# A change to a kernel

A Trainium2 kernel in Tile for eight cores. Each change is traced through the code before it is run; then its result is given, and at the end why.

## The inputs

From the reference program:

~~~python
D_MODEL = 1024
BATCH = 1
SEQ = 1024
DEPTH = 1
GRID_W = 64
CTX_LEN = 256
HEAD_DIM = 64
ATTN_HEADS = 8
ATTN_KV_HEADS = 2
GQA_GROUP = ATTN_HEADS // ATTN_KV_HEADS
RET_HEADS = 8
ATTN_WIDTH = ATTN_HEADS * HEAD_DIM
KV_WIDTH = ATTN_KV_HEADS * HEAD_DIM
RET_WIDTH = RET_HEADS * HEAD_DIM
MIX_WIDTH = ATTN_WIDTH + RET_WIDTH
IN_PROJ_WIDTH = ATTN_WIDTH + 2 * KV_WIDTH + 4 * RET_WIDTH
SPLITS = (ATTN_WIDTH, ATTN_WIDTH + KV_WIDTH, ATTN_WIDTH + 2 * KV_WIDTH,
          ATTN_WIDTH + 2 * KV_WIDTH + RET_WIDTH, ATTN_WIDTH + 2 * KV_WIDTH + 2 * RET_WIDTH,
          ATTN_WIDTH + 2 * KV_WIDTH + 3 * RET_WIDTH)
FFN_HIDDEN = -(-8 * D_MODEL // (3 * 256)) * 256
N_MOD = 6
QBLOCK = 128
RET_CHUNK = 128
ROPE_BASE = 10000.0
ATTN_SCALE = HEAD_DIM ** -0.5
EPS = 1e-6
kernel_name = 'hybrid_gqa_retention_dit_block'
_drawn_inputs = setup_float32
def setup_float32(seed: int = 0) -> dict:
    key = jax.random.key(0)
    ks = jax.random.split(key, 18)
    D = D_MODEL
    nrm = lambda k, shape: jax.random.normal(k, shape, jnp.float32)
    w = lambda k, shape, fan_in, g=1.0: nrm(k, shape) * (g * fan_in ** -0.5)
    gain = lambda k, shape: 1.0 + 0.05 * nrm(k, shape)
    gammas = 1.0 - 2.0 ** (-5.0 - jnp.arange(RET_HEADS, dtype=jnp.float32))
    base = jnp.log(-jnp.log(gammas))
    return {
        'x': nrm(ks[0], (BATCH, SEQ, D)),
        'c': nrm(ks[1], (BATCH, D)),
        'ctx': nrm(ks[2], (BATCH, CTX_LEN, D)),
        'c_ctx': nrm(ks[3], (D,)),
        'w_mod': w(ks[4], (DEPTH, D, N_MOD * D), D, 0.5),
        'b_mod': 0.02 * nrm(ks[5], (DEPTH, N_MOD * D)),
        'g_pre_mix': gain(ks[6], (DEPTH, D)),
        'g_post_mix': gain(ks[7], (DEPTH, D)),
        'g_pre_ffn': gain(ks[8], (DEPTH, D)),
        'g_post_ffn': gain(ks[9], (DEPTH, D)),
        'w_in': w(ks[10], (DEPTH, D, IN_PROJ_WIDTH), D),
        'q_norm_g': gain(ks[11], (DEPTH, HEAD_DIM)),
        'k_norm_g': gain(ks[12], (DEPTH, HEAD_DIM)),
        'ret_decay_fwd': base + 0.1 * nrm(ks[13], (DEPTH, RET_HEADS)),
        'ret_decay_bwd': base + 0.1 * nrm(ks[14], (DEPTH, RET_HEADS)),
        'w_out': w(ks[15], (DEPTH, MIX_WIDTH, D), MIX_WIDTH),
        'w_ffn_in': w(ks[16], (DEPTH, D, 2 * FFN_HIDDEN), D),
        'w_ffn_out': w(ks[17], (DEPTH, FFN_HIDDEN, D), FFN_HIDDEN),
    }
def setup_float32(seed=0):
    import zlib
    import numpy as np
    out = dict(_drawn_inputs(seed))
    spreads = {}
    factors = {'g_post_mix': 3.746,
     'g_pre_ffn': 2.991,
     'g_post_ffn': 3.8,
     'q_norm_g': 8.0,
     'k_norm_g': 8.0}
    for name, (base, spread) in spreads.items():
        noise = np.random.default_rng([zlib.crc32(name.encode()), seed]).standard_normal(out[name].shape)
        drawn = base * np.exp(spread * noise) if base else spread * noise
        out[name] = __import__('jax').numpy.asarray(drawn.astype(out[name].dtype))
    for name, factor in factors.items():
        out[name] = (out[name] * factor).astype(out[name].dtype)
    return out
def setup_inputs():
    return {k: jnp.asarray(v).astype(jnp.bfloat16) for k, v in setup_float32(0).items()}
~~~

## The kernel

This version passes the check below. Parts that the changes do not touch are left out, as marked.

~~~python
import numpy as np
import concourse.bass as bass
from concourse import mybir
BF = mybir.dt.bfloat16
H16 = mybir.dt.float16
F32 = mybir.dt.float32
ACT = mybir.ActivationFunctionType
OP = mybir.AluOpType
AX = mybir.AxisListType
ET = mybir.EngineType
EPS = 1e-6
D = 1024
HID = 2816
ALL = [list(range(8))]
DEPTH = 3
WBUFS = 19
def input_shard_spec():
    eight = ("core_a", "core_b", "hbm")
    return {
        "x": (None, eight, None),
        "c": (None, eight),
        "c_ctx": (eight,),
        "w_mod": (None, eight, None),
    }
def _tables():
# ... lines 26 to 31 left out
    rope = np.concatenate([c, c, -s, s], axis=1).astype(np.float32)
    p = np.arange(128, dtype=np.float32)
    j, i = np.meshgrid(p, p, indexing="ij")
    posrow = np.concatenate([np.tile(p + 1, (64, 1)), np.tile(128 - p, (64, 1))], axis=0)
    posc = np.stack([127 - p, p, 255 - p, 127 - p, p, 128 + p, p, p], axis=1)
    tab = np.concatenate([np.eye(128), np.maximum(i - j, 0), np.maximum(j - i, 0), posrow, posc], axis=1)
    return rope, tab.astype(ml_dtypes.bfloat16)
def kernel(tc, ins, outs):
    nc = tc.nc
    V, S, G, T = nc.vector, nc.scalar, nc.gpsimd, nc.tensor
# ... lines 42 to 50 left out
    ):
        n = [0]
        def sb(shape, dt, name, tag=None):
            return cp.tile(shape, dt, name=name, tag=tag or name)
        def tmp(shape, dt, tag, bufs=2):
            n[0] += 1
            return kp.tile(shape, dt, name=f"{tag}_{n[0]}", tag=tag, bufs=bufs)
        def psA():
            n[0] += 1
            return pp.tile([128, 1024], F32, name=f"psA{n[0]}", tag="A", bufs=2)
        def psB(shape=(128, 512), dt=F32):
            n[0] += 1
            return pp.tile(list(shape), dt, name=f"psB{n[0]}", tag="B", bufs=4)
        modr = sb([128, 8, 32], F32, "modr")
        modr2 = sb([128, 8, 32], F32, "modr2")
        KX = sb([65, 8, 256], H16, "KX")
        VX = sb([128, 8, 130], BF, "VX")
        KVr = sb([128, 8, 64], BF, "KVr")
# ... lines 69 to 77 left out
        ):
            sems = list(cc.sems)
            def bcast(dst, src, repeat=None, rearrange=None):
                s = sems.pop(0)
                kw = dict(repeat=repeat) if repeat else dict(rearrange=rearrange)
                inc = cc.remote_dma_broadcast_einops(dst, src, remote_sem=s, **kw)
                cc.wait_inc(s, inc, acquire=[dst])
            issued = []
            def wload(dst, src):
                d = nc.sync.dma_start(out=dst, in_=src)
                if len(issued) >= DEPTH:
                    tc.add_manual_dep(
                        d.ins, issued[-DEPTH].ins.name,
                        mybir.DependencyInfo(mybir.DependencyClass.Sync, mybir.DependencyReason.DATA),
                        reason="pace the weight stream")
                issued.append(d)
            def wpiece(src):
                n[0] += 1
                t = wp.tile([128, 2048], BF, name=f"w{n[0]}", tag="w")
                wload(t[:].rearrange("p (k n) -> p k n", k=src.shape[1]) if len(src.shape) == 3 else t[:], src)
                return t
            def wblock(src, c0):
                return [wpiece(src[:, 4 * h:4 * h + 4, c0:c0 + 512]) for h in range(2)]
            wmod = ins["w_mod"][0]
# ... lines 102 to 105 left out
            wm1 = wpiece(wmod[:, 0:2048])
            xt = sb([128, D], BF, "xt")
            nc.sync.dma_start(out=xt[:], in_=ins["x"][0])
            ct = sb([128, 2, D], BF, "ct", tag="s4a")
            nc.sync.dma_start(out=ct[:], in_=ins["ctx"][0].rearrange("(t p) d -> p t d", p=128))
            w_kv = wpiece(win[:, :, 512:768])
            w_qa = wblock(win, 0)
            w_kr = wblock(win, 1280)
            w_vr = wblock(win, 1792)
            w_qr = wblock(win, 768)
            w_gr = wblock(win, 2304)
            wm2 = [wpiece(wmod[:, 2048 * (1 + i):2048 * (2 + i)]) for i in range(2)]
            wo = ins["w_out"][0].rearrange("(k p) n -> p k n", p=128)
            w_o = [wblock(wo, 512 * b) for b in range(2)]
            S.preload_act_table(ACT.Exp)
            tab = sb([128, 520], BF, "tab")
            S.dma_start(out=tab[:], in_=tab_d[:, :])
            dec = sb([128, 18], BF, "dec")
            S.dma_start(out=dec[:, 0:8], in_=ins["ret_decay_fwd"][0].partition_broadcast(128))
            S.dma_start(out=dec[:, 8:16], in_=ins["ret_decay_bwd"][0].partition_broadcast(128))
            vecs = sb([80, 128], BF, "vecs")
            S.dma_start(out=vecs[0:48, :], in_=ins["b_mod"][0].rearrange("(r q) -> r q", q=128))
            for i, g in enumerate(("g_pre_mix", "g_post_mix", "g_pre_ffn", "g_post_ffn")):
                S.dma_start(out=vecs[48 + 8 * i:56 + 8 * i, :], in_=ins[g][0].rearrange("(r q) -> r q", q=128))
            gqk = sb([128, 128], BF, "gqk")
            S.dma_start(out=gqk[:, 0:64], in_=ins["q_norm_g"][0].partition_broadcast(128))
            S.dma_start(out=gqk[:, 64:128], in_=ins["k_norm_g"][0].partition_broadcast(128))
            pid = nc.gpsimd.partition_id()
            G.dma_start(out=dec[:, 16:17], in_=ins["ret_decay_fwd"][0, bass.ds(pid, 1)].partition_broadcast(128))
            G.dma_start(out=dec[:, 17:18], in_=ins["ret_decay_bwd"][0, bass.ds(pid, 1)].partition_broadcast(128))
            ropet = sb([128, 128], F32, "ropet")
            G.dma_start(out=ropet[:], in_=rope_d[bass.ds(pid * 128, 128), :])
            w_own = sb([128, 8, 128], BF, "w_own")
            G.dma_start(out=w_own[:, :, 0:64], in_=win[:, :, bass.ds(pid * 64 + 1280, 64)])
            G.dma_start(out=w_own[:, :, 64:128], in_=win[:, :, bass.ds(pid * 64 + 1792, 64)])
            KC = sb([65, 2, 256], H16, "KC")
            vpay = sb([128, 2, 65], BF, "vpay")
            VC = sb([128, 2, 2, 65], BF, "VC")
# ... lines 144 to 150 left out
            identh = sb([128, 128], H16, "identh")
            def rstd(ss, width):
                r = tmp([128, width], F32, f"rstd{width}", bufs=4)
                m = tmp([128, width], F32, f"ms{width}", bufs=4)
                V.tensor_scalar(m[:], ss, EPS, None, OP.add)
                G.tensor_tensor(r[:], m[:], mhalf[:, 0:width], OP.pow)
                return r
            def sumsq(src, s):
                junk = tmp([128, D], BF, "junk", bufs=1)
                S.activation(junk[:, 0:src.shape[-1]], src, ACT.Square, scale=1.0 / 32, accum_out=s)
            cth = sb([128, 2], F32, "cth")
            csil = sb([128, 2], BF, "csil")
# ... lines 163 to 165 left out
            V.scalar_tensor_tensor(csil[:], cth[:], 1.0, cf[:], OP.add, OP.mult)
            psm = psB([128, 16, 2])
            for b in range(16):
                T.matmul(psm[:, b, :], wm1[:, b * 128:(b + 1) * 128], csil[:], start=(b == 0), stop=True, skip_group_check=True)
            mod1 = sb([128, 32], F32, "mod1")
            V.tensor_copy(mod1[:], psm[:].rearrange("p a b -> p (a b)"))
            bcast(modr[:], mod1[:], repeat="R p f -> S p R f")
            V.tensor_copy(identh[:], ident)
            def xhat_T(src, dst, evac):
                s = tmp([128, 1], F32, "ss", bufs=4)
                sumsq(src, s[:])
                r = rstd(s[:], 1)
                xh = tmp([128, D], H16, "xh", bufs=2)
                V.tensor_scalar(xh[:], src, r[:], None, OP.mult)
                pt = psB([128, 8, 128], H16)
                for k in range(8):
                    T.transpose(pt[:, k, :], xh[:, k * 128:(k + 1) * 128], identh[:])
                evac(dst, pt[:])
            xhT = sb([128, 8, 128], H16, "xhT", tag="s2a")
            chT = sb([128, 8, 2, 128], H16, "chT", tag="s4b")
            vcopy = lambda d, s: V.tensor_copy(d, s)
            acopy = lambda d, s: S.activation(d, s, ACT.Copy)
            xhat_T(xt[:], xhT[:], vcopy)
            lg = sb([128, 18], F32, "lg")
            S.activation(lg[:], dec[:], ACT.Exp)
            V.tensor_scalar(lg[:], lg[:], -1.0, None, OP.mult)
            posc = sb([128, 8], F32, "posc")
            V.tensor_copy(posc[:], tab[:, 512:520])
            ptv = psB([128, 80], BF)
            T.transpose(ptv[:], vecs[0:80, :], tab[0:80, 0:80])
            vT = sb([128, 80], F32, "vT")
            V.tensor_copy(vT[:], ptv[:])
            xhat_T(ct[:, 0, :], chT[:, :, 0, :], acopy)
            xhat_T(ct[:, 1, :], chT[:, :, 1, :], acopy)
            Cq, Sq, Ck, Sk = (sb([128, 64], H16, f"rt{i}") for i in range(4))
            V.tensor_scalar(gqk[:, 0:64], gqk[:, 0:64], 0.125, None, OP.mult)
            for (Ct, St, o) in ((Ck, Sk, 64), (Cq, Sq, 0)):
                V.tensor_tensor(Ct[:], ropet[:, 0:64], gqk[:, o:o + 64], OP.mult)
                V.tensor_tensor(St[:, 0:32], ropet[:, 64:96], gqk[:, o + 32:o + 64], OP.mult)
                V.tensor_tensor(St[:, 32:64], ropet[:, 96:128], gqk[:, o:o + 32], OP.mult)
            ropeb = sb([128, 2, 128], BF, "ropeb")
            V.tensor_copy(ropeb[:, 0, :], ropet[:])
            V.tensor_scalar(ropeb[:, 1, :], ropet[:], 0.125, None, OP.mult)
            gkh = sb([128, 64], H16, "gkh")
            V.tensor_copy(gkh[:], gqk[:, 64:128])
            lgcol = sb([128, 8], F32, "lgcol")
            V.tensor_copy(lgcol[0:64, :], lg[0:64, 0:8])
            V.tensor_copy(lgcol[64:128, :], lg[64:128, 8:16])
            m1 = sb([128, 2, 8, 2], F32, "m1")
            V.tensor_reduce(m1[:].rearrange("p a k v -> p (a k v)"), modr[:].rearrange("p r f -> p f r"), AX.X, OP.add)
            V.tensor_tensor(m1[:].rearrange("p a k v -> p (a k) v"), m1[:].rearrange("p a k v -> p (a k) v"),
                            vT[:, 0:16].unsqueeze(2).to_broadcast([128, 16, 2]), OP.add)
            Am = sb([128, 8, 2], F32, "Am")
            V.scalar_tensor_tensor(Am[:], m1[:, 1], 1.0, vT[:, 48:56].unsqueeze(2).to_broadcast([128, 8, 2]), OP.add, OP.mult)
            hT = sb([128, 8, 128], H16, "hT", tag="s2b")
            hcT = sb([128, 8, 256], H16, "hcT", tag="s4c")
# ... lines 222 to 231 left out
            for k in range(8):
                if k % 2 == 0:
                    V.tensor_scalar(hT[:, k, :], xhT[:, k, :], Am[:, k, 0:1], m1[:, 0, k, 0:1], OP.mult, OP.add)
                else:
                    S.activation(hT[:, k, :], xhT[:, k, :], ACT.Identity, scale=Am[:, k, 0:1], bias=m1[:, 0, k, 0:1])
            for k in range(8):
                S.activation(hcT[:, k, :], chT[:, k].rearrange("p t q -> p (t q)"), ACT.Identity,
                             scale=Am[:, k, 1:2], bias=m1[:, 0, k, 1:2])
            V.tensor_scalar(wc[:], wc[:], 0.125, None, OP.mult)
            wkx = sb([128, 8, 2, 64], BF, "wkx", tag="s2d")
            def proj(w, ncol, lhs=None):
                ps = psB([128, ncol])
                for k in range(8):
                    if len(w) == 2:
                        r = w[k // 4][:, (k % 4) * 512:(k % 4) * 512 + 512]
                    else:
                        r = w[0][:, k * 256:(k + 1) * 256]
                    T.matmul(ps[:], hT[:, k, :] if lhs is None else lhs(k), r, start=(k == 0), stop=(k == 7))
                return ps
            def heads(ap):
                return ap.rearrange("p (h e) -> p h e", e=64)
            def squares(ps, H):
                sq = tmp([128, H, 64], F32, f"sq{H}", bufs=1 if H > 2 else 3)
                S.activation(sq[:], ps, ACT.Square, scale=0.125)
                return sq
            def head_ss(sq, H):
                ss = tmp([128, H], F32, f"ssh{H}", bufs=4)
                V.tensor_reduce(ss[:], sq[:], AX.X, OP.add)
                return ss
            def rope(dst, src, Ct, St, H, dt, tag, E=V):
                t1 = tmp([128, H, 64], dt, f"{tag}1", bufs=1)
                t2 = tmp([128, H, 64], dt, f"{tag}2", bufs=1)
                E.tensor_tensor(t1[:], src, Ct.unsqueeze(1).to_broadcast([128, H, 64]), OP.mult)
                for h in range(2):
                    E.tensor_tensor(t2[:, :, 32 * h:32 * h + 32], src[:, :, 32 - 32 * h:64 - 32 * h],
                                    St[:, 32 * h:32 * h + 32].unsqueeze(1).to_broadcast([128, H, 32]), OP.mult)
                E.tensor_tensor(dst, t1[:], t2[:], OP.add)
            pk = proj([w_kv], 256)
            sq = squares(heads(pk[:, 0:128]), 2)
            kraw = tmp([128, 2, 64], H16, "kraw")
            S.activation(kraw[:], heads(pk[:, 0:128]), ACT.Copy)
            S.activation(vpay[:, :, 0:64], heads(pk[:, 128:256]), ACT.Copy)
            ss = head_ss(sq, 2)
            r = rstd(ss[:], 2)
            bcast(VX[:], vpay[:].rearrange("p a b -> p (a b)"), repeat="R p f -> S p R f")
            krope = tmp([128, 2, 64], H16, "krope")
            rope(krope[:], kraw[:], Ck[:], Sk[:], 2, H16, "rk")
            kn = tmp([128, 2, 64], H16, "kn")
            V.tensor_tensor(kn[:], krope[:], r[:].unsqueeze(2).to_broadcast([128, 2, 64]), OP.mult)
            pq = proj(w_qa, 512)
            sqq = squares(heads(pq[:]), 8)
            qraw = tmp([128, 8, 64], H16, "qraw", bufs=1)
            S.activation(qraw[:], heads(pq[:]), ACT.Copy)
            pt = psB([64, 2, 128], H16)
            for h in range(2):
                T.transpose(pt[:, h, :], kn[:, h, :], identh[:])
# ... lines 288 to 292 left out
            qrope = tmp([128, 8, 64], H16, "qrope", bufs=1)
            rope(qrope[:], qraw[:], Cq[:], Sq[:], 8, H16, "rq")
            kcs = []
            for t in range(2):
                pc = proj([w_kv], 256, lambda k, t=t: hcT[:, k, t * 128:(t + 1) * 128])
                kcs.append((pc, squares(heads(pc[:, 0:128]), 2)))
                if t == 0:
                    qn = tmp([128, 8, 64], H16, "qn", bufs=1)
                    for h in range(8):
                        S.activation(qn[:, h, :], qrope[:, h, :], ACT.Copy, scale=rq[:, h:h + 1])
                S.activation(VC[:, t, :, 0:64], heads(pc[:, 128:256]), ACT.Copy)
            knc = []
            for t in range(2):
# ... lines 306 to 313 left out
            QT = sb([65, 8, 128], H16, "QT")
# ... lines 315 to 326 left out
            krr = sb([128, 8, 64], BF, "krr")
            G.tensor_copy(wkx[:], wk[:].unsqueeze(3).to_broadcast([128, 8, 2, 64]))
            rope(krr[:], krw[:], ropeb[:, 1, 0:64], ropeb[:, 1, 64:128], 8, BF, "rr")
            kd = sb([128, 8, 2, 64], BF, "kd", tag="s2c")
# ... lines 331 to 334 left out
            mxn = sb([128, 8], H16, "mxn")
            def score_x(h):
                ps = psA()
                for b in range(2):
                    T.matmul(ps[:, 512 * b:512 * b + 512], QT[0:64, h, :], KXv[0:64, 4 * b:4 * b + 4, h // 4, :], start=True, stop=True)
                V.tensor_reduce(mxx[:, h:h + 1], ps[:], AX.X, OP.max)
            def score_c(h2):
                ps = psB([128, 2, 256])
                for u in range(2):
                    h = 2 * h2 + u
                    T.matmul(ps[:, u, :], QT[0:64, h, :], KC[0:64, h // 4, :], start=(u == 0), stop=True, skip_group_check=True)
                V.tensor_reduce(mxc[:, 2 * h2:2 * h2 + 2], ps[:], AX.X, OP.max)
            def max_row(kv):
                hs = slice(4 * kv, 4 * kv + 4)
                V.tensor_tensor(mxx[:, hs], mxx[:, hs], mxc[:, hs], OP.max)
                V.tensor_scalar(mxn[:, hs], mxx[:, hs], -1.0, None, OP.mult)
                pm = psB([128, 4, 128])
                for u in range(4):
                    T.matmul(pm[64:65, u, :], mxn[:, 4 * kv + u:4 * kv + u + 1], identh[:], start=(u == 0), stop=True, skip_group_check=True)
                S.activation(QT[64:65, hs, :], pm[64:65], ACT.Copy)
            mixT = sb([128, 8, 128], BF, "mixT")
            att = sb([128, 8, 64], BF, "att")
            def attend(kv, fill=()):
                hs = slice(4 * kv, 4 * kv + 4)
                po = psB([128, 4, 65])
                fill = dict(fill)
                pts = {}
                for kt in range(11):
                    if kt < 10:
                        ps = psB([128, 512])
                        kl = KC[:, kv, kt * 128:(kt + 1) * 128] if kt < 2 else KXv[:, kt - 2, kv, :]
                        T.matmul(ps[:], kl, QT[:, hs, :], start=True, stop=True)
                        PT = tmp([128, 4, 128], BF, "PT", bufs=4)
                        S.activation(PT[:], ps[:].rearrange("p (h q) -> p h q", h=4), ACT.Exp)
                        pts[kt] = PT
                    if kt in fill:
                        fill[kt]()
                    if kt > 0:
                        j = kt - 1
                        vv = VC[:, j, kv, :] if j < 2 else VX[:, j - 2, 65 * kv:65 * kv + 65]
                        for u in range(4):
                            T.matmul(po[:, u, :], pts[j][:, u, :], vv, start=(j == 0 and u == 0), stop=(j == 9), skip_group_check=True)
                return po
            def att_norm(kv, po):
                hs = slice(4 * kv, 4 * kv + 4)
                rs = tmp([128, 4, 1], F32, "rs")
                V.reciprocal(rs[:], po[:, :, 64:65])
                V.tensor_tensor(att[:, hs, :], po[:, :, 0:64], rs[:].to_broadcast([128, 4, 64]), OP.mult)
                pt = psB([128, 2, 128], BF)
                for j in range(2):
                    T.transpose(pt[:, j, :], att[:, 4 * kv + 2 * j:4 * kv + 2 * j + 2, :].rearrange("p a b -> p (a b)"), ident)
                S.activation(mixT[:, 2 * kv:2 * kv + 2, :], pt[:], ACT.Copy)
            score_x(0)
            score_x(1)
            pvr = proj(w_vr, 512)
            vrw = tmp([128, 8, 64], BF, "vrw", bufs=1)
            vsum = tmp([128, 8], F32, "vsum", bufs=1)
            S.activation(vrw[:], heads(pvr[:]), ACT.Copy)
            vr = sb([128, 8, 64], BF, "vr")
            vt = tmp([128, 8, 64], F32, "sl")
            G.tensor_tensor(vt[:, :, 0:32], vrw[:, :, 0:32], vrw[:, :, 32:64], OP.add)
            for w in (16, 8, 4, 2, 1):
                G.tensor_tensor(vt[:, :, 0:w], vt[:, :, 0:w], vt[:, :, w:2 * w], OP.add)
            G.tensor_scalar(vsum[:], vt[:, :, 0], 1.0 / 64, None, OP.mult)
            G.tensor_tensor(vr[:], vrw[:], vsum[:].unsqueeze(2).to_broadcast([128, 8, 64]), OP.subtract)
            score_x(2)
            score_x(3)
            score_c(0)
            score_c(1)
            max_row(0)
            pkv = psB([128, 8, 64])
            for h in range(8):
                T.matmul(pkv[:, h, :], kd[:, h].rearrange("p a b -> p (a b)"), vr[:, h, :], start=(h == 0), stop=True, skip_group_check=True)
            kvs = sb([128, 8, 64], BF, "kvs")
            S.activation(kvs[:], pkv[:], ACT.Copy)
            bcast(KVr[:], kvs[:], rearrange="R p S f -> S p R f")
            score_x(4)
            score_x(5)
            st0 = psB([128, 64])
            kdc = sb([128, 2, 2, 64], BF, "kdc")
            vrc = sb([128, 2, 64], BF, "vrc")
            vcs = sb([128, 2], F32, "vcs")
            stf = sb([128, 8, 64], F32, "stf", tag="s2e")
            stb = sb([128, 8, 64], BF, "stb")
            def own_state():
                for t in range(2):
                    po = psB([128, 128])
                    for k in range(8):
                        T.matmul(po[:], hcT[:, k, t * 128:(t + 1) * 128], w_own[:, k, :], start=(k == 0), stop=(k == 7))
                    for d in range(2):
                        S.activation(kdc[:, t, d, :], po[:, 0:64], ACT.Copy, scale=wc[:, d, t:t + 1])
                    V.tensor_reduce(vcs[:, t:t + 1], po[:, 64:128], AX.X, OP.add)
                    V.tensor_scalar(vcs[:, t:t + 1], vcs[:, t:t + 1], 1.0 / 64, None, OP.mult)
                    V.tensor_scalar(vrc[:, t, :], po[:, 64:128], vcs[:, t:t + 1], None, OP.subtract)
                for t in range(2):
                    T.matmul(st0[:], kdc[:, t].rearrange("p a b -> p (a b)"), vrc[:, t, :], start=(t == 0), stop=(t == 1))
                V.tensor_copy(stf[0:64, 0, :], st0[0:64, :])
                V.tensor_copy(stf[64:128, 7, :], st0[64:128, :])
            own_state()
            po0 = attend(0)
            score_x(6)
            for c in range(7):
                V.scalar_tensor_tensor(stf[0:64, c + 1, :], stf[0:64, c, :], gam[0:64, :], KVr[0:64, c, :], OP.mult, OP.add)
                b = 7 - c
                V.scalar_tensor_tensor(stf[64:128, b - 1, :], stf[64:128, b, :], gam[64:128, :], KVr[64:128, b, :], OP.mult, OP.add)
            G.tensor_copy(stb[:], stf[:])
            bcast(STr[:], stb[:], rearrange="R p S f -> S p R f")
            score_x(7)
            score_c(2)
            score_c(3)
            max_row(1)
            pqr = proj(w_qr, 512)
            qrw = tmp([128, 8, 64], BF, "krw", bufs=1)
            S.activation(qrw[:], heads(pqr[:]), ACT.Copy)
            qrr = sb([128, 8, 64], BF, "qrr")
            rope(qrr[:], qrw[:], ropeb[:, 0, 0:64], ropeb[:, 0, 64:128], 8, BF, "rr", E=G)
            E1 = tmp([128, 8, 128], BF, "xh", bufs=2)
            E2 = tmp([128, 8, 128], BF, "xh", bufs=2)
            dcT = sb([128, 8, 128], BF, "dcT")
            mask = sb([128, 8, 128], BF, "mask")
            for h in range(8):
                S.activation(E1[:, h, :], tab[:, 128:256], ACT.Exp, scale=lg[:, h:h + 1])
                S.activation(E2[:, h, :], tab[:, 256:384], ACT.Exp, scale=lg[:, 8 + h:9 + h])
                S.activation(dcT[:, h, :], tab[:, 384:512], ACT.Exp, scale=lgcol[:, h:h + 1])
            G.tensor_tensor(mask[:], E1[:], E2[:], OP.mult)
            G.tensor_tensor(mask[:], mask[:], ident.unsqueeze(1).to_broadcast([128, 8, 128]), OP.add)
            po1 = attend(1)
            att_norm(0, po0)
            pg = proj(w_gr, 512)
            th = tmp([128, 512], F32, "sl")
            gs = sb([128, 512], F32, "gs")
            S.activation(th[:], pg[:], ACT.Tanh, scale=0.5)
            V.scalar_tensor_tensor(gs[:], th[:], 1.0, pg[:], OP.add, OP.mult)
            pt = psB([128, 4, 128], BF)
            for j in range(4):
                T.transpose(pt[:, j, :], krr[:, 2 * j:2 * j + 2, :].rearrange("p a b -> p (a b)"), ident)
            kT = sb([128, 4, 128], BF, "kTr")
            S.activation(kT[:], pt[:], ACT.Copy)
            pt = psB([128, 8, 128], BF)
            qq = sb([128, 8, 2, 64], BF, "qq", tag="s2c")
            G.tensor_copy(qq[:], qrr[:].unsqueeze(2).to_broadcast([128, 8, 2, 64]))
            for h in range(8):
                T.transpose(pt[:, h, :], qq[:, h].rearrange("p a b -> p (a b)"), ident)
            qT = sb([128, 8, 128], BF, "qTr", tag="s2d")
            S.activation(qT[:], pt[:], ACT.Copy)
            qdT = sb([128, 8, 128], BF, "qdT")
            V.tensor_tensor(qdT[:], qT[:], dcT[:], OP.mult)
            inn = sb([128, 2, 4, 128], BF, "inn")
            for par in range(2):
                pi = psB([128, 4, 128])
                rows = slice(64 * par, 64 * par + 64)
                for j in range(4):
                    T.matmul(pi[:, j, :], kT[rows, j, :], qT[rows, 2 * j + par, :], start=(j == 0), stop=True, skip_group_check=True)
                V.tensor_tensor(inn[:, par], pi[:], mask[:].rearrange("p (j t) q -> p t j q", t=2)[:, par], OP.mult)
            att_norm(1, po1)
            pr = psB([128, 8, 64])
            for h in range(8):
                T.matmul(pr[:, h, :], inn[:, h % 2, h // 2, :], vr[:, h, :], start=(h == 0), stop=False, skip_group_check=True)
            for h in range(8):
                T.matmul(pr[:, h, :], qdT[:, h, :], STr[:, h, :], start=False, stop=True, skip_group_check=True)
# ... lines 495 to 497 left out
            gsr = sb([128, 8, 64], F32, "gsr", tag="s2e")
            V.scalar_tensor_tensor(gsr[:], heads(gs[:]), 0.5, r[:].unsqueeze(2).to_broadcast([128, 8, 64]), OP.mult, OP.mult)
            retb = sb([128, 512], BF, "retb")
            V.tensor_tensor(heads(retb[:]), pr[:], gsr[:], OP.mult)
            psm = psB([128, 32])
            for b in range(32):
                T.matmul(psm[:, b:b + 1], wm2[b // 16][:, (b % 16) * 128:(b % 16) * 128 + 128], csil[:, 0:1], start=(b == 0), stop=True, skip_group_check=True)
            mod2 = sb([128, 32], F32, "mod2")
            S.activation(mod2[:], psm[:], ACT.Copy)
            bcast(modr2[:], mod2[:], repeat="R p f -> S p R f")
            pm = psA()
            def out_half(half, b):
                for k4 in range(4):
                    T.matmul(pm[:, 512 * b:512 * b + 512], mixT[:, 4 * half + k4, :], w_o[b][half][:, 512 * k4:512 * k4 + 512],
                             start=(half == 0 and k4 == 0), stop=(half == 1 and k4 == 3))
# ... lines 513 to 531 left out
            for g in range(2):
# ... lines 533 to 541 left out
                Grow.append(t)
            def rstd2(pair):
                r = tmp([128, 1], F32, "rstd1", bufs=4)
                m = tmp([128, 1], F32, "ms1", bufs=4)
                V.scalar_tensor_tensor(m[:], pair[:, 0:1], EPS, pair[:, 1:2], OP.add, OP.add)
                G.tensor_tensor(r[:], m[:], mhalf[:, 0:1], OP.pow)
                return r
# ... lines 549 to 552 left out
            for b in range(2):
                cs = slice(512 * b, 512 * b + 512)
                V.scalar_tensor_tensor(nres[:, cs], pm[:, cs], r[:], Grow[0][:, cs], OP.mult, OP.mult)
                V.tensor_tensor(xn[:, cs], nres[:, cs], xt[:, cs], OP.add)
                sumsq(xn[:, cs], fss[:, b:b + 1])
            r = rstd2(fss)
            xh = tmp([128, D], H16, "xh", bufs=2)
            V.tensor_scalar(xh[:, 0:512], xn[:, 0:512], r[:], None, OP.mult)
            S.activation(xh[:, 512:1024], xn[:, 512:1024], ACT.Copy, scale=r[:])
            pt = psB([128, 8, 128], H16)
            for k in range(8):
                T.transpose(pt[:, k, :], xh[:, k * 128:(k + 1) * 128], identh[:])
# ... lines 565 to 614 left out
~~~

## The check

Each version is built for the chip and then run in the instruction-level simulator with its race detector on. The run must end, and the outputs must be finite and agree with the reference within bounds. A version can fail by a data race, a semaphore race, a deadlock, NaN or inf, wrong values, a read of memory that it has not written, or a refusal by the build. The simulator fills memory that was never written with NaN and refuses most reads of bytes that still belong to an earlier tile. Tile gives a tile its slot at its first write; tiles of one tag take their slots in the order in which the code first writes them, while other ready work may be reordered; a deadlock over slots is found when the kernel is built.

## Change 1, to the kernel above

~~~diff
--- before.py
+++ after.py
@@ -13,7 +13,7 @@
 HID = 2816
 ALL = [list(range(8))]
 DEPTH = 3
-WBUFS = 19
+WBUFS = 18
 def input_shard_spec():
     eight = ("core_a", "core_b", "hbm")
     return {
@@ -83,6 +83,9 @@
                 inc = cc.remote_dma_broadcast_einops(dst, src, remote_sem=s, **kw)
                 cc.wait_inc(s, inc, acquire=[dst])
             issued = []
+            gates = []
+            def dep(d, on, why):
+                tc.add_manual_dep(d, on, mybir.DependencyInfo(mybir.DependencyClass.Sync, mybir.DependencyReason.DATA), reason=why)
             def wload(dst, src):
                 d = nc.sync.dma_start(out=dst, in_=src)
                 if len(issued) >= DEPTH:
@@ -108,36 +111,22 @@
             nc.sync.dma_start(out=xt[:], in_=ins["x"][0])
             ct = sb([128, 2, D], BF, "ct", tag="s4a")
             nc.sync.dma_start(out=ct[:], in_=ins["ctx"][0].rearrange("(t p) d -> p t d", p=128))
-            w_kv = wpiece(win[:, :, 512:768])
-            w_qa = wblock(win, 0)
-            w_kr = wblock(win, 1280)
-            w_vr = wblock(win, 1792)
-            w_qr = wblock(win, 768)
-            w_gr = wblock(win, 2304)
-            wm2 = [wpiece(wmod[:, 2048 * (1 + i):2048 * (2 + i)]) for i in range(2)]
-            wo = ins["w_out"][0].rearrange("(k p) n -> p k n", p=128)
-            w_o = [wblock(wo, 512 * b) for b in range(2)]
+            vecs = sb([80, 128], BF, "vecs")
+            nc.sync.dma_start(out=vecs[0:48, :], in_=ins["b_mod"][0].rearrange("(r q) -> r q", q=128))
+            for i, g in enumerate(("g_pre_mix", "g_post_mix", "g_pre_ffn", "g_post_ffn")):
+                nc.sync.dma_start(out=vecs[48 + 8 * i:56 + 8 * i, :], in_=ins[g][0].rearrange("(r q) -> r q", q=128))
             S.preload_act_table(ACT.Exp)
             tab = sb([128, 520], BF, "tab")
             S.dma_start(out=tab[:], in_=tab_d[:, :])
             dec = sb([128, 18], BF, "dec")
             S.dma_start(out=dec[:, 0:8], in_=ins["ret_decay_fwd"][0].partition_broadcast(128))
             S.dma_start(out=dec[:, 8:16], in_=ins["ret_decay_bwd"][0].partition_broadcast(128))
-            vecs = sb([80, 128], BF, "vecs")
-            S.dma_start(out=vecs[0:48, :], in_=ins["b_mod"][0].rearrange("(r q) -> r q", q=128))
-            for i, g in enumerate(("g_pre_mix", "g_post_mix", "g_pre_ffn", "g_post_ffn")):
-                S.dma_start(out=vecs[48 + 8 * i:56 + 8 * i, :], in_=ins[g][0].rearrange("(r q) -> r q", q=128))
             gqk = sb([128, 128], BF, "gqk")
-            S.dma_start(out=gqk[:, 0:64], in_=ins["q_norm_g"][0].partition_broadcast(128))
-            S.dma_start(out=gqk[:, 64:128], in_=ins["k_norm_g"][0].partition_broadcast(128))
             pid = nc.gpsimd.partition_id()
             G.dma_start(out=dec[:, 16:17], in_=ins["ret_decay_fwd"][0, bass.ds(pid, 1)].partition_broadcast(128))
             G.dma_start(out=dec[:, 17:18], in_=ins["ret_decay_bwd"][0, bass.ds(pid, 1)].partition_broadcast(128))
             ropet = sb([128, 128], F32, "ropet")
             G.dma_start(out=ropet[:], in_=rope_d[bass.ds(pid * 128, 128), :])
-            w_own = sb([128, 8, 128], BF, "w_own")
-            G.dma_start(out=w_own[:, :, 0:64], in_=win[:, :, bass.ds(pid * 64 + 1280, 64)])
-            G.dma_start(out=w_own[:, :, 64:128], in_=win[:, :, bass.ds(pid * 64 + 1792, 64)])
             KC = sb([65, 2, 256], H16, "KC")
             vpay = sb([128, 2, 65], BF, "vpay")
             VC = sb([128, 2, 2, 65], BF, "VC")
@@ -168,46 +157,57 @@
             for b in range(16):
                 T.matmul(psm[:, b, :], wm1[:, b * 128:(b + 1) * 128], csil[:], start=(b == 0), stop=True, skip_group_check=True)
             mod1 = sb([128, 32], F32, "mod1")
-            V.tensor_copy(mod1[:], psm[:].rearrange("p a b -> p (a b)"))
+            gate = V.tensor_copy(mod1[:], psm[:].rearrange("p a b -> p (a b)"))
+            V.tensor_copy(identh[:], ident)
             bcast(modr[:], mod1[:], repeat="R p f -> S p R f")
-            V.tensor_copy(identh[:], ident)
-            def xhat_T(src, dst, evac):
+            n[0] += 1
+            w_kv = [wp.tile([128, 2048], BF, name=f"w{n[0]}", tag="w")]
+            for hf in range(2):
+                wload(w_kv[0][:, 1024 * hf:1024 * hf + 1024].rearrange("p (k n) -> p k n", k=4), win[:, 4 * hf:4 * hf + 4, 512:768])
+                dep(issued[-1].ins, gate.ins.name, "after the mod exchange")
+            nc.sync.dma_start(out=gqk[:, 64:128], in_=ins["k_norm_g"][0].partition_broadcast(128))
+            nc.sync.dma_start(out=gqk[:, 0:64], in_=ins["q_norm_g"][0].partition_broadcast(128))
+            w_qa = wblock(win, 0)
+            w_kr = wblock(win, 1280)
+            w_vr = wblock(win, 1792)
+            w_own = sb([128, 8, 128], BF, "w_own")
+            w_qr = wblock(win, 768)
+            w_gr = wblock(win, 2304)
+            wm2 = [wpiece(wmod[:, 2048 * (1 + i):2048 * (2 + i)]) for i in range(2)]
+            wo = ins["w_out"][0].rearrange("(k p) n -> p k n", p=128)
+            w_o = [wblock(wo, 512 * b) for b in range(2)]
+            def xhat(src):
                 s = tmp([128, 1], F32, "ss", bufs=4)
                 sumsq(src, s[:])
                 r = rstd(s[:], 1)
-                xh = tmp([128, D], H16, "xh", bufs=2)
+                xh = tmp([128, D], H16, "xh", bufs=3)
                 V.tensor_scalar(xh[:], src, r[:], None, OP.mult)
+                return xh
+            def transposes(xh):
                 pt = psB([128, 8, 128], H16)
                 for k in range(8):
                     T.transpose(pt[:, k, :], xh[:, k * 128:(k + 1) * 128], identh[:])
-                evac(dst, pt[:])
+                return pt
             xhT = sb([128, 8, 128], H16, "xhT", tag="s2a")
             chT = sb([128, 8, 2, 128], H16, "chT", tag="s4b")
-            vcopy = lambda d, s: V.tensor_copy(d, s)
-            acopy = lambda d, s: S.activation(d, s, ACT.Copy)
-            xhat_T(xt[:], xhT[:], vcopy)
+            xh = xhat(xt[:])
             lg = sb([128, 18], F32, "lg")
             S.activation(lg[:], dec[:], ACT.Exp)
-            V.tensor_scalar(lg[:], lg[:], -1.0, None, OP.mult)
-            posc = sb([128, 8], F32, "posc")
-            V.tensor_copy(posc[:], tab[:, 512:520])
+            ch = [xhat(ct[:, t, :]) for t in range(2)]
+            G.dma_start(out=w_own[:, :, 0:64], in_=win[:, :, bass.ds(pid * 64 + 1280, 64)])
+            G.dma_start(out=w_own[:, :, 64:128], in_=win[:, :, bass.ds(pid * 64 + 1792, 64)])
+            pt = transposes(xh)
+            V.tensor_copy(xhT[:], pt[:])
+            for t in range(2):
+                pt = transposes(ch[t])
+                S.activation(chT[:, :, t, :], pt[:], ACT.Copy)
             ptv = psB([128, 80], BF)
             T.transpose(ptv[:], vecs[0:80, :], tab[0:80, 0:80])
             vT = sb([128, 80], F32, "vT")
             V.tensor_copy(vT[:], ptv[:])
-            xhat_T(ct[:, 0, :], chT[:, :, 0, :], acopy)
-            xhat_T(ct[:, 1, :], chT[:, :, 1, :], acopy)
-            Cq, Sq, Ck, Sk = (sb([128, 64], H16, f"rt{i}") for i in range(4))
-            V.tensor_scalar(gqk[:, 0:64], gqk[:, 0:64], 0.125, None, OP.mult)
-            for (Ct, St, o) in ((Ck, Sk, 64), (Cq, Sq, 0)):
-                V.tensor_tensor(Ct[:], ropet[:, 0:64], gqk[:, o:o + 64], OP.mult)
-                V.tensor_tensor(St[:, 0:32], ropet[:, 64:96], gqk[:, o + 32:o + 64], OP.mult)
-                V.tensor_tensor(St[:, 32:64], ropet[:, 96:128], gqk[:, o:o + 32], OP.mult)
-            ropeb = sb([128, 2, 128], BF, "ropeb")
-            V.tensor_copy(ropeb[:, 0, :], ropet[:])
-            V.tensor_scalar(ropeb[:, 1, :], ropet[:], 0.125, None, OP.mult)
-            gkh = sb([128, 64], H16, "gkh")
-            V.tensor_copy(gkh[:], gqk[:, 64:128])
+            V.tensor_scalar(lg[:], lg[:], -1.0, None, OP.mult)
+            posc = sb([128, 8], F32, "posc")
+            V.tensor_copy(posc[:], tab[:, 512:520])
             lgcol = sb([128, 8], F32, "lgcol")
             V.tensor_copy(lgcol[0:64, :], lg[0:64, 0:8])
             V.tensor_copy(lgcol[64:128, :], lg[64:128, 8:16])
@@ -234,9 +234,17 @@
                     V.tensor_scalar(hT[:, k, :], xhT[:, k, :], Am[:, k, 0:1], m1[:, 0, k, 0:1], OP.mult, OP.add)
                 else:
                     S.activation(hT[:, k, :], xhT[:, k, :], ACT.Identity, scale=Am[:, k, 0:1], bias=m1[:, 0, k, 0:1])
-            for k in range(8):
-                S.activation(hcT[:, k, :], chT[:, k].rearrange("p t q -> p (t q)"), ACT.Identity,
-                             scale=Am[:, k, 1:2], bias=m1[:, 0, k, 1:2])
+            Cq, Sq, Ck, Sk = (sb([128, 64], H16, f"rt{i}") for i in range(4))
+            V.tensor_scalar(gqk[:, 0:64], gqk[:, 0:64], 0.125, None, OP.mult)
+            for (Ct, St, o) in ((Ck, Sk, 64), (Cq, Sq, 0)):
+                V.tensor_tensor(Ct[:], ropet[:, 0:64], gqk[:, o:o + 64], OP.mult)
+                V.tensor_tensor(St[:, 0:32], ropet[:, 64:96], gqk[:, o + 32:o + 64], OP.mult)
+                V.tensor_tensor(St[:, 32:64], ropet[:, 96:128], gqk[:, o:o + 32], OP.mult)
+            ropeb = sb([128, 2, 128], BF, "ropeb")
+            V.tensor_copy(ropeb[:, 0, :], ropet[:])
+            V.tensor_scalar(ropeb[:, 1, :], ropet[:], 0.125, None, OP.mult)
+            gkh = sb([128, 64], H16, "gkh")
+            V.tensor_copy(gkh[:], gqk[:, 64:128])
             V.tensor_scalar(wc[:], wc[:], 0.125, None, OP.mult)
             wkx = sb([128, 8, 2, 64], BF, "wkx", tag="s2d")
             def proj(w, ncol, lhs=None):
@@ -266,11 +274,19 @@
                     E.tensor_tensor(t2[:, :, 32 * h:32 * h + 32], src[:, :, 32 - 32 * h:64 - 32 * h],
                                     St[:, 32 * h:32 * h + 32].unsqueeze(1).to_broadcast([128, H, 32]), OP.mult)
                 E.tensor_tensor(dst, t1[:], t2[:], OP.add)
-            pk = proj([w_kv], 256)
+            def context_h(ks, E):
+                for k in ks:
+                    src = chT[:, k].rearrange("p t q -> p (t q)")
+                    if E is S:
+                        S.activation(hcT[:, k, :], src, ACT.Identity, scale=Am[:, k, 1:2], bias=m1[:, 0, k, 1:2])
+                    else:
+                        E.tensor_scalar(hcT[:, k, :], src, Am[:, k, 1:2], m1[:, 0, k, 1:2], OP.mult, OP.add)
+            pk = proj(w_kv, 256)
             sq = squares(heads(pk[:, 0:128]), 2)
             kraw = tmp([128, 2, 64], H16, "kraw")
             S.activation(kraw[:], heads(pk[:, 0:128]), ACT.Copy)
             S.activation(vpay[:, :, 0:64], heads(pk[:, 128:256]), ACT.Copy)
+            context_h((0, 1, 2), G)
             ss = head_ss(sq, 2)
             r = rstd(ss[:], 2)
             bcast(VX[:], vpay[:].rearrange("p a b -> p (a b)"), repeat="R p f -> S p R f")
@@ -278,6 +294,8 @@
             rope(krope[:], kraw[:], Ck[:], Sk[:], 2, H16, "rk")
             kn = tmp([128, 2, 64], H16, "kn")
             V.tensor_tensor(kn[:], krope[:], r[:].unsqueeze(2).to_broadcast([128, 2, 64]), OP.mult)
+            context_h((3, 4), S)
+            context_h((5, 6, 7), V)
             pq = proj(w_qa, 512)
             sqq = squares(heads(pq[:]), 8)
             qraw = tmp([128, 8, 64], H16, "qraw", bufs=1)
@@ -294,12 +312,11 @@
             rope(qrope[:], qraw[:], Cq[:], Sq[:], 8, H16, "rq")
             kcs = []
             for t in range(2):
-                pc = proj([w_kv], 256, lambda k, t=t: hcT[:, k, t * 128:(t + 1) * 128])
+                pc = proj(w_kv, 256, lambda k, t=t: hcT[:, k, t * 128:(t + 1) * 128])
                 kcs.append((pc, squares(heads(pc[:, 0:128]), 2)))
                 if t == 0:
                     qn = tmp([128, 8, 64], H16, "qn", bufs=1)
-                    for h in range(8):
-                        S.activation(qn[:, h, :], qrope[:, h, :], ACT.Copy, scale=rq[:, h:h + 1])
+                    V.tensor_tensor(qn[:], qrope[:], rq[:].unsqueeze(2).to_broadcast([128, 8, 64]), OP.mult)
                 S.activation(VC[:, t, :, 0:64], heads(pc[:, 128:256]), ACT.Copy)
             knc = []
             for t in range(2):
@@ -384,6 +401,10 @@
                 for j in range(2):
                     T.transpose(pt[:, j, :], att[:, 4 * kv + 2 * j:4 * kv + 2 * j + 2, :].rearrange("p a b -> p (a b)"), ident)
                 S.activation(mixT[:, 2 * kv:2 * kv + 2, :], pt[:], ACT.Copy)
+            E1 = tmp([128, 8, 128], BF, "xh", bufs=3)
+            E2 = tmp([128, 8, 128], BF, "xh", bufs=3)
+            dcT = sb([128, 8, 128], BF, "dcT")
+            mask = sb([128, 8, 128], BF, "mask")
             score_x(0)
             score_x(1)
             pvr = proj(w_vr, 512)
@@ -397,19 +418,6 @@
                 G.tensor_tensor(vt[:, :, 0:w], vt[:, :, 0:w], vt[:, :, w:2 * w], OP.add)
             G.tensor_scalar(vsum[:], vt[:, :, 0], 1.0 / 64, None, OP.mult)
             G.tensor_tensor(vr[:], vrw[:], vsum[:].unsqueeze(2).to_broadcast([128, 8, 64]), OP.subtract)
-            score_x(2)
-            score_x(3)
-            score_c(0)
-            score_c(1)
-            max_row(0)
-            pkv = psB([128, 8, 64])
-            for h in range(8):
-                T.matmul(pkv[:, h, :], kd[:, h].rearrange("p a b -> p (a b)"), vr[:, h, :], start=(h == 0), stop=True, skip_group_check=True)
-            kvs = sb([128, 8, 64], BF, "kvs")
-            S.activation(kvs[:], pkv[:], ACT.Copy)
-            bcast(KVr[:], kvs[:], rearrange="R p S f -> S p R f")
-            score_x(4)
-            score_x(5)
             st0 = psB([128, 64])
             kdc = sb([128, 2, 2, 64], BF, "kdc")
             vrc = sb([128, 2, 64], BF, "vrc")
@@ -431,61 +439,76 @@
                 V.tensor_copy(stf[0:64, 0, :], st0[0:64, :])
                 V.tensor_copy(stf[64:128, 7, :], st0[64:128, :])
             own_state()
-            po0 = attend(0)
-            score_x(6)
+            for h in range(8):
+                S.activation(E1[:, h, :], tab[:, 128:256], ACT.Exp, scale=lg[:, h:h + 1])
+                S.activation(E2[:, h, :], tab[:, 256:384], ACT.Exp, scale=lg[:, 8 + h:9 + h])
+                S.activation(dcT[:, h, :], tab[:, 384:512], ACT.Exp, scale=lgcol[:, h:h + 1])
+            score_x(2)
+            score_x(3)
+            score_c(0)
+            score_c(1)
+            pkv = psB([128, 8, 64])
+            for h in range(8):
+                T.matmul(pkv[:, h, :], kd[:, h].rearrange("p a b -> p (a b)"), vr[:, h, :], start=(h == 0), stop=True, skip_group_check=True)
+            kvs = sb([128, 8, 64], BF, "kvs")
+            S.activation(kvs[:], pkv[:], ACT.Copy)
+            bcast(KVr[:], kvs[:], rearrange="R p S f -> S p R f")
+            max_row(0)
+            score_x(4)
+            score_x(5)
+            qrr = sb([128, 8, 64], BF, "qrr")
+            qq = sb([128, 8, 2, 64], BF, "qq", tag="s2c")
+            kT = sb([128, 4, 128], BF, "kTr")
+            qT = sb([128, 8, 128], BF, "qTr", tag="s2d")
+            qdT = sb([128, 8, 128], BF, "qdT")
+            inn = sb([128, 2, 4, 128], BF, "inn")
+            mod2 = sb([128, 32], F32, "mod2")
+            def ret_q():
+                pqr = proj(w_qr, 512)
+                qrw = tmp([128, 8, 64], BF, "krw", bufs=1)
+                S.activation(qrw[:], heads(pqr[:]), ACT.Copy)
+                rope(qrr[:], qrw[:], ropeb[:, 0, 0:64], ropeb[:, 0, 64:128], 8, BF, "rr", E=G)
+                G.tensor_copy(qq[:], qrr[:].unsqueeze(2).to_broadcast([128, 8, 2, 64]))
+            def mod_2():
+                psm = psB([128, 32])
+                for b in range(32):
+                    T.matmul(psm[:, b:b + 1], wm2[b // 16][:, (b % 16) * 128:(b % 16) * 128 + 128], csil[:, 0:1], start=(b == 0), stop=True, skip_group_check=True)
+                S.activation(mod2[:], psm[:], ACT.Copy)
+            po0 = attend(0, {2: lambda: score_x(6), 4: ret_q, 5: lambda: score_x(7), 7: lambda: score_c(2), 9: lambda: score_c(3)})
+            G.tensor_tensor(mask[:], E1[:], E2[:], OP.mult)
+            G.tensor_tensor(mask[:], mask[:], ident.unsqueeze(1).to_broadcast([128, 8, 128]), OP.add)
+            mod_2()
+            max_row(1)
             for c in range(7):
                 V.scalar_tensor_tensor(stf[0:64, c + 1, :], stf[0:64, c, :], gam[0:64, :], KVr[0:64, c, :], OP.mult, OP.add)
                 b = 7 - c
                 V.scalar_tensor_tensor(stf[64:128, b - 1, :], stf[64:128, b, :], gam[64:128, :], KVr[64:128, b, :], OP.mult, OP.add)
             G.tensor_copy(stb[:], stf[:])
             bcast(STr[:], stb[:], rearrange="R p S f -> S p R f")
-            score_x(7)
-            score_c(2)
-            score_c(3)
-            max_row(1)
-            pqr = proj(w_qr, 512)
-            qrw = tmp([128, 8, 64], BF, "krw", bufs=1)
-            S.activation(qrw[:], heads(pqr[:]), ACT.Copy)
-            qrr = sb([128, 8, 64], BF, "qrr")
-            rope(qrr[:], qrw[:], ropeb[:, 0, 0:64], ropeb[:, 0, 64:128], 8, BF, "rr", E=G)
-            E1 = tmp([128, 8, 128], BF, "xh", bufs=2)
-            E2 = tmp([128, 8, 128], BF, "xh", bufs=2)
-            dcT = sb([128, 8, 128], BF, "dcT")
-            mask = sb([128, 8, 128], BF, "mask")
-            for h in range(8):
-                S.activation(E1[:, h, :], tab[:, 128:256], ACT.Exp, scale=lg[:, h:h + 1])
-                S.activation(E2[:, h, :], tab[:, 256:384], ACT.Exp, scale=lg[:, 8 + h:9 + h])
-                S.activation(dcT[:, h, :], tab[:, 384:512], ACT.Exp, scale=lgcol[:, h:h + 1])
-            G.tensor_tensor(mask[:], E1[:], E2[:], OP.mult)
-            G.tensor_tensor(mask[:], mask[:], ident.unsqueeze(1).to_broadcast([128, 8, 128]), OP.add)
-            po1 = attend(1)
-            att_norm(0, po0)
+            bcast(modr2[:], mod2[:], repeat="R p f -> S p R f")
             pg = proj(w_gr, 512)
             th = tmp([128, 512], F32, "sl")
             gs = sb([128, 512], F32, "gs")
-            S.activation(th[:], pg[:], ACT.Tanh, scale=0.5)
-            V.scalar_tensor_tensor(gs[:], th[:], 1.0, pg[:], OP.add, OP.mult)
-            pt = psB([128, 4, 128], BF)
-            for j in range(4):
-                T.transpose(pt[:, j, :], krr[:, 2 * j:2 * j + 2, :].rearrange("p a b -> p (a b)"), ident)
-            kT = sb([128, 4, 128], BF, "kTr")
-            S.activation(kT[:], pt[:], ACT.Copy)
-            pt = psB([128, 8, 128], BF)
-            qq = sb([128, 8, 2, 64], BF, "qq", tag="s2c")
-            G.tensor_copy(qq[:], qrr[:].unsqueeze(2).to_broadcast([128, 8, 2, 64]))
-            for h in range(8):
-                T.transpose(pt[:, h, :], qq[:, h].rearrange("p a b -> p (a b)"), ident)
-            qT = sb([128, 8, 128], BF, "qTr", tag="s2d")
-            S.activation(qT[:], pt[:], ACT.Copy)
-            qdT = sb([128, 8, 128], BF, "qdT")
-            V.tensor_tensor(qdT[:], qT[:], dcT[:], OP.mult)
-            inn = sb([128, 2, 4, 128], BF, "inn")
-            for par in range(2):
+            def ret_k():
+                S.activation(th[:], pg[:], ACT.Tanh, scale=0.5)
+                V.scalar_tensor_tensor(gs[:], th[:], 1.0, pg[:], OP.add, OP.mult)
+                pt = psB([128, 4, 128], BF)
+                for j in range(4):
+                    T.transpose(pt[:, j, :], krr[:, 2 * j:2 * j + 2, :].rearrange("p a b -> p (a b)"), ident)
+                S.activation(kT[:], pt[:], ACT.Copy)
+            def ret_qt():
+                pt = psB([128, 8, 128], BF)
+                for h in range(8):
+                    T.transpose(pt[:, h, :], qq[:, h].rearrange("p a b -> p (a b)"), ident)
+                S.activation(qT[:], pt[:], ACT.Copy)
+                V.tensor_tensor(qdT[:], qT[:], dcT[:], OP.mult)
+            def inner(par):
                 pi = psB([128, 4, 128])
                 rows = slice(64 * par, 64 * par + 64)
                 for j in range(4):
                     T.matmul(pi[:, j, :], kT[rows, j, :], qT[rows, 2 * j + par, :], start=(j == 0), stop=True, skip_group_check=True)
                 V.tensor_tensor(inn[:, par], pi[:], mask[:].rearrange("p (j t) q -> p t j q", t=2)[:, par], OP.mult)
+            po1 = attend(1, {1: lambda: att_norm(0, po0), 2: ret_k, 4: ret_qt, 6: lambda: inner(0), 8: lambda: inner(1)})
             att_norm(1, po1)
             pr = psB([128, 8, 64])
             for h in range(8):
@@ -499,12 +522,6 @@
             V.scalar_tensor_tensor(gsr[:], heads(gs[:]), 0.5, r[:].unsqueeze(2).to_broadcast([128, 8, 64]), OP.mult, OP.mult)
             retb = sb([128, 512], BF, "retb")
             V.tensor_tensor(heads(retb[:]), pr[:], gsr[:], OP.mult)
-            psm = psB([128, 32])
-            for b in range(32):
-                T.matmul(psm[:, b:b + 1], wm2[b // 16][:, (b % 16) * 128:(b % 16) * 128 + 128], csil[:, 0:1], start=(b == 0), stop=True, skip_group_check=True)
-            mod2 = sb([128, 32], F32, "mod2")
-            S.activation(mod2[:], psm[:], ACT.Copy)
-            bcast(modr2[:], mod2[:], repeat="R p f -> S p R f")
             pm = psA()
             def out_half(half, b):
                 for k4 in range(4):
~~~

### Trace

1. The diff, in order.
 - `WBUFS` 19 to 18.
 - `gates` and `dep` are added.
 - `vecs` DMAs move to the sync queue. The weight loads move after the mod exchange. `w_kv` becomes a one-element list loaded in two halves, each with a dep on `gate`. `gqk` loads follow it on sync.
 - `xhat_T` splits into `xhat` and `transposes`. Tag `xh` gets 3 buffers.
 - Rope tables move after `hT`.
 - `hcT` is filled by `context_h` on Pool, ScalarE and VectorE.
 - `qn` becomes one VectorE multiply.
 - `E1`/`E2`/`dcT` and `own_state` move earlier.
 - `attend` now receives fills: scores, `ret_q`, `att_norm(0)`, `ret_k`, `ret_qt`, `inner`.
 - `mod_2` and the `modr2` broadcast move earlier.

2. Weight slots. Printed pieces before the FFN: `wm1` 1, `w_kv` 1, then `w_qa`, `w_kr`, `w_vr`, `w_qr`, `w_gr` 2 each (10), `wm2` 2, `w_o` 4, total 18. All 18 fit in 18 slots with no release needed. A nineteenth piece takes a released slot, first that of `wm1`, whose only printed readers are the 16 `psm` matmuls. FFN loads are in left-out lines that the change does not touch. No early piece waits on a late one.

3. Can the gate stall the sync queue for ever? `gate` copies `psm`, which needs `wm1` and `csil`. `wm1` is issued before the gated load, and nothing printed between the gated load and `csil` feeds `csil`. The load of `c` is in left-out, unaltered lines. `vecs`, `xt` and `ct` are also ahead of the gate. `gqk` sits behind it, and its readers now come after `hT`. No cycle.

4. `w_kv` halves. hf=0 fills columns 0:1024 as k=4, n=256 from `win[:, 0:4, 512:768]`; hf=1 fills 1024:2048 from k 4 to 7. `proj` reads `w[0][:, k*256:(k+1)*256]`: k=0 at 0, k=4 at 1024, k=7 at 1792:2048. `len(w)` is 1, so that branch is taken. All bytes are written first.

5. Moved reads. `lg` is exponentiated, then negated after the transposes, still ahead of `lgcol`. `posc` and `vT` stay before the `m1` work. `gqk`, `Cq`..`Sk`, `ropeb` and `gkh` stand before the first printed `rope`. `w_own` gets its tile before its two Pool DMAs, and `own_state` reads it later. `identh` is written before the transposes. Each name is bound before use in the printed code.

6. `xh` tag. First writes: x, ctx0, ctx1, `E1`, `E2`, then the FFN `xh`. The three early tiles take three slots; `E1` needs x's transposes done, which are earlier PE work. `E1` and `E2` end at the Pool `mask` multiply, before the FFN `xh`. The FFN line still says `tmp([128, D], H16, "xh", bufs=2)` while the others say 3. Does the disagreement matter? With three slots nothing waits oddly. With two, ctx1 waits for x's transposes, which need only `identh` and a B slot, so there is no cycle either. Whether the builder rejects differing counts is not shown; this stays a residual risk. Space: one more `xh` is 2048 bytes per partition, one fewer weight slot saves 4096, so the sum falls.

7. `context_h`. Pool takes k 0,1,2, ScalarE 3,4, VectorE 5,6,7: all eight k, once each. `src` is 2×128=256 columns, matching `hcT[:, k, :]`. Operands `chT`, `Am`, `m1` and `hcT` are all SBUF, so the Pool ban on PSUM is not touched. The scalars are fp32 [128,1]. All three writers precede the context `proj` and `own_state`, and Tile's tracked tile accesses add the cross-engine waits. `Am*x+m1` equals the Identity form.

8. `qn`. `rq` was indexed `rq[:, h:h+1]`, h 0 to 7, so it has eight columns; `unsqueeze(2)` and broadcast give [128,8,64]. Same product per head. The writes cover all of `qn`.

9. PSUM. Tag A: two tiles of 4096 bytes, four banks; tag B four banks. Accumulation: the Trainium skill's PSUM page says a starting matmul clears bits over its whole bank in the quadrants it writes. `po` starts only at j=0,u=0; fills use other tiles in other banks, so `score_x(6)` or `ret_q` in between cannot clear `po`'s bits.

10. B slots in `attend(0)`. First writes: ps0, ps1, po0, ps2, ps3, ps4, `pqr`, and so on to ps7, `score_c(2)`, ps9, `score_c(3)`. po0 is the only long hold, leaving three; each ps ends at its Exp, `pqr` at the `qrw` copy, score tiles at a max reduce. None of those readers needs a later B tile.

11. B slots in `attend(1)`. Held on entry: po0 and `pg`. ps0 and ps1 make four. `att_norm(0)` at kt=1 needs a slot for `pt`: exp of ps0 or the po0 reads free one. Those po0 reads sit on VectorE behind the `stf` chain, which waits for `KVr` from all cores; every core sends it before `attend(0)`. po1 then takes another freed slot. At kt=2, ps2 enters, then `ret_k` reads `pg`. Live after that: po1, ps, one fill tile. At kt=6 and 8 `pi` ends at a VectorE multiply. The last trip kt=10 has no ps and drains j=9. No cycle appears.

12. Score and max order. `max_row(0)` follows `score_x(0..3)` and `score_c(0),(1)`. `max_row(1)` follows `score_x(4),(5)` and, inside `attend(0)`, keys 2, 5, 7, 9: heads 6, 7 and pairs 2, 3. All eight columns exist. Row 64 of `QT[:, 4:8]` is written before `attend(1)`, and `attend(0)` reads only heads 0 to 3.

13. Shared tags. `qq` reuses `s2c` after `kd`; `kd`'s last printed read, `pkv`, precedes `attend(0)`. `qT` follows `wkx` in `s2d`; `gsr` follows `stf` in `s2e` after the `stb` copy. `qrw` follows the retention `krw`, with `rr` scratch passing from VectorE to Pool by slot release. Each predecessor's readers are earlier.

14. Broadcasts. Printed order of `sems.pop(0)`: `modr`, `VX`, `KVr`, `STr`, `modr2`, same before and after, with left-out pops unmoved. Each call still takes its own semaphore and its own destination, so no increment can satisfy another's wait. `mod2` is written in `mod_2` before its broadcast.

15. Retention data. `ret_q` (key 4) writes `qrr`, `qq`; `ret_k` (2) writes `kT`, `gs`; `ret_qt` (4) writes `qT`, `qdT` using early `dcT`; `inner(0)`, `inner(1)` (6, 8) use `kT`, `qT`, `mask`. `pr` reads them afterwards. Values agree with the old formulas.

16. Weighing: no fault follows from the printed lines. The riskiest new access is po0 surviving into `attend(1)` beside `pg` with only four B slots; `S.activation(PT[:], ..., ACT.Exp)` frees ps0 without needing a later tile, which closes it. The unequal `bufs` for `xh` and Pool's pointer-scalar form leave some doubt at the build. The forecast is a pass.

Verdict before the run: it passes the check (chance of passing: 74 in 100).

### Result

The version was refused by the build.

~~~text
AssertionError: In a pool, same tags must have the same bufs, align_bytes and offset, but bufs 2 != 3 or align_bytes 32 != 32 or offset None != None for xh
~~~

## Trying a fix

Step 6 of the trace met this fault and left it as a residual risk. The message's "bufs 2 != 3 ... for xh" is the printed FFN line `xh = tmp([128, D], H16, "xh", bufs=2)` against the three calls that now say `bufs=3`; `align_bytes` and `offset` agree. That line has to say 3.

~~~diff
--- before.py
+++ after.py
@@ -574,5 +574,5 @@
                 sumsq(xn[:, cs], fss[:, b:b + 1])
             r = rstd2(fss)
-            xh = tmp([128, D], H16, "xh", bufs=2)
+            xh = tmp([128, D], H16, "xh", bufs=3)
             V.tensor_scalar(xh[:, 0:512], xn[:, 0:512], r[:], None, OP.mult)
             S.activation(xh[:, 512:1024], xn[:, 512:1024], ACT.Copy, scale=r[:])
~~~

All four printed `xh` calls then ask for 3 buffers, so the assertion has nothing to compare unequal. The tag already takes 3 slots of 2048 bytes, offset by the 4096 bytes of the dropped weight slot, so space does not grow. The build stopped early, so slot deadlocks, races or another disagreement, in a left-out line perhaps, may still be hidden. The moved fills and the moved broadcasts are the likeliest places. Chance of passing: 72 in 100.

The patched version passed the check.

The run confirms that the FFN `xh` request was the fault: with its count at 3 the build goes through and the whole check passes. The patch cures the fault and gives up nothing of the change. Lowering the three other requests to 2 is the other place to mend, untried, and would give up the third buffer. The disagreement that the forecast feared in a left-out line did not show. The patched version was not run on a chip.

## Why change 1 failed

The rule comes from the build's own message: in one pool, all requests of a tag must agree in `bufs`, `align_bytes` and `offset`. `tmp` passes its `bufs` argument straight to `kp.tile`, so each call states the count again for the shared tag. Before the change all four printed `xh` requests said 2, so the FFN line, which the diff does not touch, was consistent there.

On a chip. The build refuses this version, so no program exists and nothing reaches a chip.

The trace in hindsight. Step 6 reached the exact place and then let it go. It quoted `tmp([128, D], H16, "xh", bufs=2)` against the others' 3 and asked "Does the disagreement matter?", but answered only for slot waits: with three slots or with two no cycle arises. It left "Whether the builder rejects differing counts is not shown" as a residual risk, and step 16 weighed it as mere doubt.

The printed code offered evidence. The count is handed over on each call but belongs to a tag that all the requests share, and the change itself edited `E1` and `E2` to match `xhat`. A slot count that two requests state differently has no single value, so the mismatch deserved more weight than the slot waits did.

Step 10's list of first writes leaves out ps8, which comes between `score_c(2)` and ps9; it ends at its Exp like the others, so nothing there changes. The pass of the patched version bears out that the build and the simulator found no second fault.

To carry over. When a change alters `bufs`, `align_bytes` or `offset` for a tag, find every request of that tag in the same pool, including those outside the diff, and compare the values: the build refuses any that differ.
